# A change to a kernel

A Trainium2 kernel in Tile for eight cores. Each change is traced through the code before it is run; then its result is given, and at the end why.

## The inputs

From the reference program:

~~~python
D_MODEL = 1024
BATCH = 1
SEQ = 2048
DEPTH = 1
N_ATTN_HEADS = 8
N_KV_HEADS = 2
HEAD_DIM = 64
ATTN_WIDTH = N_ATTN_HEADS * HEAD_DIM
N_IDX_HEADS = 4
IDX_DIM = 64
TOPK_MAX = 256
Q_BLOCK = 128
NUM_BUCKETS = 32
MAX_DISTANCE = 128
SSD_D_INNER = D_MODEL // 2
SSD_HEAD_DIM = 64
SSD_N_HEADS = SSD_D_INNER // SSD_HEAD_DIM
SSD_N_GROUPS = 2
SSD_D_STATE = 128
CONV_WIDTH = 4
CHUNK = 128
CONV_DIM = SSD_D_INNER + 2 * SSD_N_GROUPS * SSD_D_STATE
D_FF = 4 * D_MODEL
MIX_WIDTH = ATTN_WIDTH + SSD_D_INNER
EPS = 1e-6
IN_SPLIT_SIZES = (ATTN_WIDTH, N_KV_HEADS * HEAD_DIM, N_KV_HEADS * HEAD_DIM,
                  N_IDX_HEADS * IDX_DIM, IDX_DIM, N_IDX_HEADS,
                  SSD_D_INNER, CONV_DIM, SSD_N_HEADS)
IN_PROJ_DIM = (ATTN_WIDTH + 4 * N_KV_HEADS * HEAD_DIM // 2 + N_IDX_HEADS * IDX_DIM
               + IDX_DIM + N_IDX_HEADS + SSD_D_INNER + CONV_DIM + SSD_N_HEADS)
kernel_name = "hymba_dsa_ssd_hybrid_layer"
_drawn_inputs = setup_float32
def setup_float32(seed: int = 0) -> dict:
    key = jax.random.key(0)
    ks = jax.random.split(key, 20)
    f32 = jnp.float32
    def gain(k, n):
        return 1.0 + 0.05 * jax.random.normal(k, (DEPTH, n), f32)
    dt0 = jnp.exp(jax.random.uniform(ks[9], (DEPTH, SSD_N_HEADS), f32)
                  * (math.log(0.1) - math.log(0.001)) + math.log(0.001))
    return {
        "x": jax.random.normal(ks[0], (BATCH, SEQ, D_MODEL), f32),
        "norm_pre_mix": gain(ks[1], D_MODEL),
        "norm_post_mix": gain(ks[2], D_MODEL),
        "norm_pre_mlp": gain(ks[3], D_MODEL),
        "norm_post_mlp": gain(ks[4], D_MODEL),
        "w_in": jax.random.normal(ks[5], (DEPTH, D_MODEL, IN_PROJ_DIM), f32) * D_MODEL ** -0.5,
        "k_idx_ln_w": gain(ks[6], IDX_DIM),
        "k_idx_ln_b": 0.02 * jax.random.normal(ks[7], (DEPTH, IDX_DIM), f32),
        "conv_w": jax.random.normal(ks[8], (DEPTH, CONV_WIDTH, CONV_DIM), f32) * CONV_WIDTH ** -0.5,
        "conv_b": 0.02 * jax.random.normal(ks[10], (DEPTH, CONV_DIM), f32),
        "dt_bias": dt0 + jnp.log(-jnp.expm1(-dt0)),
        "a_log": jnp.log(jax.random.uniform(ks[11], (DEPTH, SSD_N_HEADS), f32, 1.0, 16.0)),
        "d_skip": 1.0 + 0.1 * jax.random.normal(ks[12], (DEPTH, SSD_N_HEADS), f32),
        "ssd_norm_w": gain(ks[13], SSD_D_INNER),
        "w_out": jax.random.normal(ks[14], (DEPTH, MIX_WIDTH, D_MODEL), f32) * MIX_WIDTH ** -0.5,
        "w_mlp_up": jax.random.normal(ks[15], (DEPTH, D_MODEL, D_FF), f32) * D_MODEL ** -0.5,
        "w_mlp_down": jax.random.normal(ks[16], (DEPTH, D_FF, D_MODEL), f32) * D_FF ** -0.5,
        "rel_bias": 0.5 * jax.random.normal(ks[17], (NUM_BUCKETS, N_ATTN_HEADS), f32),
    }
def setup_float32(seed=0):
    import zlib
    import numpy as np
    out = dict(_drawn_inputs(seed))
    spreads = {}
    factors = {'k_idx_ln_w': 3.561, 'k_idx_ln_b': 7.267, 'conv_b': 2.802}
    for name, (base, spread) in spreads.items():
        noise = np.random.default_rng([zlib.crc32(name.encode()), seed]).standard_normal(out[name].shape)
        drawn = base * np.exp(spread * noise) if base else spread * noise
        out[name] = __import__('jax').numpy.asarray(drawn.astype(out[name].dtype))
    for name, factor in factors.items():
        out[name] = (out[name] * factor).astype(out[name].dtype)
    return out
def setup_inputs():
    return {k: jnp.asarray(v).astype(jnp.bfloat16) for k, v in setup_float32(0).items()}
~~~

## The kernel

This version passes the check below. Parts that the changes do not touch are left out, as marked.

~~~python
import math
import numpy as np
import ml_dtypes
import concourse.bass as bass
from concourse import mybir
BF = mybir.dt.bfloat16
F32 = mybir.dt.float32
F16 = mybir.dt.float16
I16 = mybir.dt.int16
AF = mybir.ActivationFunctionType
ALU = mybir.AluOpType
AX = mybir.AxisListType
GROUPS = [list(range(8))]
# ... lines 14 to 22 left out
OHW = 376
# ... lines 24 to 41 left out
def _mask():
# ... lines 43 to 45 left out
    lo = np.broadcast_to(-k * 2.0 ** -24, (8, 128, 1024))
    hi = np.where(k <= 8 * i + c, -(1024 + k) * 2.0 ** -24, -20000.0)
    return np.concatenate([lo, hi], 2).astype(np.float16)
def kernel(tc, ins, outs):
    nc = tc.nc
    V, S, G, T, Y = nc.vector, nc.scalar, nc.gpsimd, nc.tensor, nc.sync
# ... lines 52 to 55 left out
    le = (r[:, None] <= r[None, :]).astype(np.float32)
# ... lines 57 to 70 left out
    arena = es.enter_context(tc.sbuf_pool(name="arena", bufs=1))
    psum = es.enter_context(tc.psum_pool(name="psum", bufs=2))
    def big(shape, dt, name):
        return psum.tile(shape, dt, name=name, tag="big")
    def pa(shape, dt, name):
        return psum.tile(shape, dt, name=name, tag="a")
    def pcn(shape, dt, name):
        return psum.tile(shape, dt, name=name, tag="c")
    def ct(shape, dt, name):
        return const.tile(shape, dt, name=name, tag=name)
    W0, WO, RP = 0, 42240, 58624
    def at_off(shape, dt, name, off):
        return arena.tile(shape, dt, name=name, tag=name, offset=off)
# ... lines 84 to 88 left out
    def et(shape, dt, name, bufs=1, tag=None):
        return early.tile(shape, dt, name=name, tag=tag or name, bufs=bufs)
    def after(dma, x_):
        tc.add_manual_dep(dma.ins, x_.ins.name, mybir.DependencyInfo(mybir.DependencyClass.Sync, mybir.DependencyReason.DATA),
                          reason="transfer order")
        return dma
    xc = [at_off([128, 1024], BF, f"xc{i}", RP + 2048 * i) for i in range(2)]
    xs = [ct([128, 1024], BF, f"xs{i}") for i in range(2)]
    xh = at_off([3, 1024], BF, "xh", RP + 4096)
    w_in = ins["w_in"][0].rearrange("(k p) n -> p k n", p=128)
    offs = {}
    o = W0
    wt = {}
    for nm, a, b in (("I", 768, 1092), ("K", 512, 768), ("X", 1604, 2636), ("Q", 0, 512), ("Z", 1092, 1604)):
        wt[nm] = at_off([128, 8, b - a], BF, f"w_{nm}", o)
        offs[nm] = (a, b)
        o += (b - a) * 16
    assert o <= WO
    pcc = ct([128, NPC], BF, "pcc")
    cb = ct([128, 258], BF, "cb")
    cf = ct([128, 384], F32, "cf")
    mkc = at_off([128, 2048], F16, "mkc", RP + 26624)
    lnw = ct([128, 2], BF, "lnw")
# ... lines 112 to 117 stand in the diff
        S.dma_start(out=wpre[:], in_=ins["norm_pre_mix"][0].rearrange("(k p) -> p k", p=128))
    S.dma_start(out=wt["I"][:], in_=w_in[:, :, 768:1092])
    S.dma_start(out=cf[:], in_=cf_d[:])
    for i in range(2):
# ... lines 122 to 127 stand in the diff
        for hf in range(2):
            G.dma_start(out=lnw[64 * hf:64 * hf + 64, 0:1], in_=ins["k_idx_ln_w"][0].rearrange("(p o) -> p o", o=1))
            G.dma_start(out=lnw[64 * hf:64 * hf + 64, 1:2], in_=ins["k_idx_ln_b"][0].rearrange("(p o) -> p o", o=1))
    G.dma_start(out=lnrow[:, 0, :], in_=ins["k_idx_ln_w"][0].partition_broadcast(128))
    G.dma_start(out=lnrow[:, 1, :], in_=ins["k_idx_ln_b"][0].partition_broadcast(128))
    G.dma_start(out=rel[0:32, :], in_=ins["rel_bias"][:])
    Y.dma_start(out=wt["K"][:], in_=w_in[:, :, 512:768])
    Y.dma_start(out=mkc[:], in_=mk_d[bass.ds(pid, 1)].rearrange("c p n -> (c p) n"))
    identb, leb, hind = cb[:, 0:128], cb[:, 128:256], cb[:, 256:258]
    identf, lef, gtf = cf[:, 0:128], cf[:, 128:256], cf[:, 256:384]
    halosel, oh, cless = pcc[0:3, 0:3], pcc[0:33, 3:3 + OHW], pcc[:, 3 + OHW:]
    onef = ct([128, 128], F32, "onef")
    G.memset(onef[:], 1.0)
    epsc = ct([128, 1], F32, "epsc")
    V.memset(epsc[:], EPS)
    onec = ct([128, 1], F32, "onec")
    V.memset(onec[:], 1.0)
    zeroc = ct([128, 1], F32, "zeroc")
    V.memset(zeroc[:], 0.0)
    def rsqrt_mean(dst, ss, n, np_=128):
        S.activation(dst, ss, AF.Ln, bias=epsc[0:np_], scale=1.0 / n)
        S.activation(dst, dst, AF.Exp, bias=zeroc[0:np_], scale=-0.5)
    uc = et([128, 8, 260], BF, "uc")
    us = et([128, 8, 256], BF, "us")
    ss5 = ct([128, 5], F32, "ss5")
    rs5 = ct([128, 5], F32, "rs5")
    def norm_tile(idx, xt, np_=128):
        jk = at_off([128, 1024], BF, f"jk{idx}", RP + 6144 + 2048 * idx)
        if idx != 1:
            S.activation(jk[0:np_], xt[:], AF.Square, bias=zeroc[0:np_], accum_out=ss5[0:np_, idx:idx + 1])
        else:
            V.tensor_tensor_reduce(out=jk[0:np_], in0=xt[:], in1=xt[:], scale=1.0, scalar=0.0, op0=ALU.mult, op1=ALU.add,
# ... lines 160 to 171 stand in the diff
            inc = cc.remote_dma_broadcast_einops(dst, src, remote_sem=cc.sems[0], **{kind: pat})
            cc.wait_inc(cc.sems[0], inc, acquire=[dst])
    kif = et([128, 2, 2, 64], F32, "kif")
    kit = et([128, 256], BF, "kit")
    kiall = et([128, 8, 256], BF, "kiall")
    qit = et([128, 2, 256], BF, "qit")
    sqq = et([128, 2, 256], BF, "sqq")
    sdiag = et([128, 2, 4, 128], BF, "sdiag")
    kv = et([128, 512], BF, "kv")
    kvall = et([128, 8, 512], BF, "kvall")
    eb = ct([128, 8, 32], BF, "eb")
    qt = et([128, 4, 256], BF, "qt")
    xr = et([128, 8, 260], BF, "xr")
    dtr = et([128, 2, 8], F32, "dtr")
    R = [at_off([128, 4, 1024], BF, "R0", RP), at_off([128, 4, 2048], BF, "R1", RP + 8192)]
    key = [et([128, 1024], I16, "keyA"), et([128, 2048], I16, "keyB")]
    sw = []
    ET = mybir.EngineType
    def ki_proj(c2):
        ps = pcn([128, 64], F32, "kip")
        for kk in range(8):
            T.matmul(ps[:], lhsT=us[:, kk, 128 * c2:128 * c2 + 128], rhs=wt["I"][:, kk, 256:320], start=kk == 0, stop=kk == 7)
        st = ct([128, 6], F32, f"kst{c2}")
        mv = ct([128, 2], F32, f"kmv{c2}")
        V.bn_stats(out=st[:], in_=ps[:])
        V.bn_aggr(out=mv[:], in_=st[:])
        rsqrt_mean(mv[:, 1:2], mv[:, 1:2], 1)
        V.tensor_scalar(out=kif[:, c2], in0=ps[:].unsqueeze(1).to_broadcast([128, 2, 64]), scalar1=mv[:, 0:1], scalar2=mv[:, 1:2],
                        op0=ALU.subtract, op1=ALU.mult)
# ... lines 201 to 203 left out
        V.tensor_scalar(out=kit[:, 128 * c2:128 * c2 + 128], in0=pt[:], scalar1=lnw[:, 0:1], scalar2=lnw[:, 1:2], op0=ALU.mult, op1=ALU.add)
    def qi_proj(m):
        ps = pcn([128, 256], F32, "qip")
# ... lines 207 to 209 left out
        G.tensor_tensor(out=sqq[:, m, :], in0=qit[:, m, :], in1=qit[:, m, :], op=ALU.mult)
        return cp
    def wi_proj(a):
        ps = pcn([128, 8], F32, "wip")
# ... lines 214 to 218 left out
        V.tensor_tensor(out=ab[:], in0=sg[:], in1=ps[:, 0:4], op=ALU.mult)
        sw.append(ab)
        return ps, sg, ab
    def wi_scale(a, ps, sg, ab):
# ... lines 223 to 227 left out
        V.tensor_scalar(out=qn[:], in0=ps[:, 4:8], scalar1=1e-18, scalar2=None, op0=ALU.max)
        S.activation(qn[:], qn[:], AF.Ln, bias=zeroc[:])
        S.activation(qn[:], qn[:], AF.Exp, bias=zeroc[:], scale=0.5)
        V.tensor_tensor_reduce(out=jk4[:], in0=ab[:], in1=qn[:], scale=kb[:], scalar=0.0, op0=ALU.mult, op1=ALU.add, accum_out=den[:])
        V.tensor_scalar(out=den[:], in0=den[:], scalar1=1e-30, scalar2=8.0 / 8000.0, op0=ALU.max, op1=ALU.mult)
        V.reciprocal(den[:], den[:])
        sd = ct([128, 4], F32, f"sd{a}")
        V.tensor_scalar(out=sd[:], in0=sg[:], scalar1=den[:], scalar2=None, op0=ALU.mult)
        G.tensor_tensor(out=sdiag[:, a], in0=identb.unsqueeze(1).to_broadcast([128, 4, 128]),
                        in1=sd[:].unsqueeze(2).to_broadcast([128, 4, 128]), op=ALU.mult)
    def k_proj():
        ps = pcn([128, 256], F32, "kp")
        for kk in range(8):
            T.matmul(ps[:], lhsT=wt["K"][:, kk, 0:128], rhs=uc[:, kk, 3:259], start=kk == 0, stop=kk == 7)
        S.copy(kv[:, 0:256], ps[:])
    def v_proj():
        ps = pcn([128, 2, 128], F32, "vp")
        for c2 in range(2):
            for kk in range(8):
                T.matmul(ps[:, c2, :], lhsT=uc[:, kk, 3 + 128 * c2:131 + 128 * c2], rhs=wt["K"][:, kk, 128:256], start=kk == 0, stop=kk == 7)
        S.copy(kv[:, 256:512], ps[:].rearrange("p a b -> p (a b)"))
    def dt_proj(c2):
# ... lines 250 to 256 stand in the diff
            T.matmul(ps[:, 0:259], lhsT=wt["X"][:, kk, 128 * m:128 * m + 128], rhs=uc[:, kk, 0:259], start=kk == 0, stop=kk == 7)
        S.copy(xr[:, m, 0:259], ps[:, 0:259])
    def q_proj(r4):
        ps = pcn([128, 256], F32, "qp")
# ... lines 261 to 266 stand in the diff
        for q2 in range(2):
            cc = 2 * b + q2
            for h2 in range(2):
                hp = 64 * h2
                T.matmul(pss[h2][:, q2, :], lhsT=qit[hp:hp + 64, m, 128 * a:128 * a + 128],
                         rhs=kiv[hp:hp + 64, 64 * cc:64 * cc + 64, :], start=True, stop=True)
        for h2 in range(2):
            h = 2 * m + h2
            dst = R[a][:, h, 1024 * b:1024 * b + 1024]
            src = pss[h2][:].rearrange("p a b -> p (a b)")
            if h2 == 0:
                S.activation(dst, src, AF.Relu, bias=zeroc[:], scale=sw[a][:, h:h + 1])
            else:
                V.tensor_scalar(out=dst, in0=src, scalar1=sw[a][:, h:h + 1], scalar2=0.0, op0=ALU.mult, op1=ALU.max)
    def scores(a, ch):
        ps = pa([128, 512], F32, "scp")
        for h in range(4):
            T.matmul(ps[:], lhsT=sdiag[:, a, h, :], rhs=R[a][:, h, 512 * ch:512 * ch + 512], start=h == 0, stop=h == 3)
        kx = key[a][:, 512 * ch:512 * ch + 512]
        m0 = 512 * ch + 1024 * (1 - a)
        V.tensor_tensor(out=kx.bitcast(F16), in0=ps[:], in1=mkc[:, m0:m0 + 512], op=ALU.add)
# ... lines 288 to 297 stand in the diff
        gather(kiall[:], kit[:])
        kb2 = ct([128, 2], F32, "kb2")
        V.tensor_reduce(out=kb2[:], in_=lnrow[:], axis=AX.X, op=ALU.max, apply_absolute_value=True)
        kb = ct([128, 1], F32, "kb")
        V.tensor_reduce(out=kb[:], in_=kb2[:], axis=AX.X, op=ALU.add)
        qcp = qi_proj(1)
# ... lines 304 to 315 stand in the diff
            with nc.allow_non_contiguous_dma(reason="small vector"):
                Y.dma_start(out=t[:], in_=src)
            return t
        hrow = ct([128, 3, 8], BF, "hrow")
        for i, nm in enumerate(("dt_bias", "a_log", "d_skip")):
            Y.dma_start(out=hrow[:, i, :], in_=ins[nm][0].partition_broadcast(128))
        for kk in range(8):
            for g in range(2):
                Y.dma_start(out=wt["Q"][:, kk, :].rearrange("p (r g d) -> p r g d", r=4, g=2)[:, :, g, :],
                            in_=w_in[:, kk, 256 * g:256 * g + 256].rearrange("p (r d) -> p r d", r=4))
        convw = ct([128, 4, 8], BF, "convw")
        with nc.allow_non_contiguous_dma(reason="small vector"):
            for t4 in range(4):
                Y.dma_start(out=convw[:, t4, :], in_=ins["conv_w"][0, t4].rearrange("(m p) -> p m", p=128))
        convb = pvec("convb", ins["conv_b"][0].rearrange("(m p) -> p m", p=128), 8)
        Y.dma_start(out=wt["Z"][:], in_=w_in[:, :, 1092:1604])
        snw = pvec("snw", ins["ssd_norm_w"][0].rearrange("(m p) -> p m", p=128), 4)
        snwf = ct([128, 4], F32, "snwf")
        G.tensor_copy(out=snwf[:], in_=snw[:])
        dsk = ct([128, 4], BF, "dsk")
        for hf in range(2):
            with nc.allow_non_contiguous_dma(reason="small vector"):
                Y.dma_start(out=dsk[64 * hf:64 * hf + 64, :],
                            in_=ins["d_skip"][0].rearrange("(m two) -> two m", two=2)[hf].partition_broadcast(64))
        wpm = ct([128, 1024], BF, "wpm")
        wpl = ct([128, 1024], BF, "wpl")
        wpo = ct([128, 1024], BF, "wpo")
        Y.dma_start(out=wpm[:], in_=ins["norm_post_mix"][0].partition_broadcast(128))
        Y.dma_start(out=wpl[:], in_=ins["norm_pre_mlp"][0].partition_broadcast(128))
# ... lines 345 to 377 stand in the diff
    hit = [et([128, 1024 * (a + 1)], BF, f"hit{a}") for a in range(2)]
    for a in range(2):
        V.memset(cand[a][0][:], 0.0)
    def search(a, n):
        V.tensor_scalar(out=hit[a][:], in0=key[a][:], scalar1=cand[a][n % 2][:], scalar2=0.0, op0=ALU.is_ge, op1=ALU.add, accum_out=cnt[a][:])
# ... lines 383 to 389 stand in the diff
        if n >= LEAD:
            search(1, n - LEAD)
# ... lines 392 to 405 stand in the diff
    adt = et([128, 2, 8], F32, "adt")
    e1 = et([128, 2, 8], F32, "e1")
    r1 = et([128, 2, 8], F32, "r1")
    aneg = et([128, 8], F32, "aneg")
    e24 = et([128, 2, 24], F32, "e24")
    tot = et([128, 2, 8], F32, "tot")
    ssend = et([128, 528], BF, "ssend")
    yd = at_off([128, 2, 512], BF, "yd", W0)
    S0b = et([128, 512], BF, "S0b")
    adh = et([128, 2, 2, 8], BF, "adh")
    sall = at_off([128, 8, 528], BF, "sall", W0 + 4096)
    vaug = at_off([128, 16, 2, 192], BF, "vaug", W0 + 20736)
    P = {}
    po = RP
    for j in range(16):
        for g in range(2):
            P[g, j] = at_off([128, 4, 256 - 16 * j], BF, f"P{g}_{j}", po)
            po += 8 * (256 - 16 * j)
    def qk(j, g):
        Wj = 256 - 16 * j
        ps = big([128, 4, 256], F32, "sps")
        for b in range(2):
            T.matmul(ps[:, 2 * b:2 * b + 2, 0:Wj], lhsT=kvall[64 * g:64 * g + 64, j // 2, 128 * (j % 2):128 * (j % 2) + 128],
# ... lines 429 to 435 left out
    def qks(n):
        c = 0
        for _ in range(n):
            if qk_list:
                c += qk(*qk_list.pop(0))
        return c
# ... lines 442 to 444 left out
    xt = [et([128, 6, 128], BF, f"xt{c2}") for c2 in range(2)]
    def ssd_decay(c2):
        ps = pcn([128, 24], F32, "csp")
        T.matmul(ps[:, 0:8], lhsT=lef, rhs=adt[:, c2, :], start=True, stop=True)
        T.matmul(ps[:, 8:16], lhsT=gtf, rhs=adt[:, c2, :], start=True, stop=True)
        T.matmul(ps[:, 16:24], lhsT=onef[:], rhs=adt[:, c2, :], start=True, stop=True)
        S.activation(e24[:, c2, :], ps[:], AF.Exp, bias=zeroc[:])
        return S.copy(tot[:, c2, :], ps[:, 16:24])
    def ssd_x(c2):
        xtp = pcn([128, 6, 128], BF, "xtp")
        for m in range(6):
            T.transpose(xtp[:, m, :], xv[:, m, 128 * c2:128 * c2 + 128], identb)
        S.copy(xt[c2][:], xtp[:])
        G.tensor_tensor(out=Xt[c2][:], in0=xt[c2][:, 0:4, :].rearrange("p m (h d) -> p (m h) d", h=2),
                        in1=dt_[:, c2, :].unsqueeze(2).to_broadcast([128, 8, 64]), op=ALU.mult)
        G.tensor_tensor(out=Xd[c2][:], in0=Xt[c2][:], in1=e24[:, c2, 8:16].unsqueeze(2).to_broadcast([128, 8, 64]), op=ALU.mult)
    def ssd_cb(c2):
        cbm = et([128, 2, 128], BF, "cbm", bufs=2)
        cbs = et([128, 2, 128], BF, "cbs", bufs=2)
        ps = pcn([128, 2, 128], F32, "cbp")
        for g in range(2):
            T.matmul(ps[:, g, :], lhsT=xv[:, 4 + g, 128 * c2:128 * c2 + 128], rhs=xv[:, 6 + g, 128 * c2:128 * c2 + 128], start=True, stop=True)
        S.copy(cbs[:], ps[:])
        G.tensor_tensor(out=cbm[:], in0=cbs[:], in1=leb.unsqueeze(1).to_broadcast([128, 2, 128]), op=ALU.mult)
        return cbm
    def ssd_dr(c2, hh):
        dr = at_off([128, 2, 4, 128], BF, f"dr{c2}{hh}", WO + 4096 * c2 + 2048 * hh)
        for lo2 in range(2):
            G.tensor_tensor(out=dr[:, lo2], in0=leb.unsqueeze(1).to_broadcast([128, 4, 128]),
                            in1=adh[:, lo2, c2, 4 * hh:4 * hh + 4].unsqueeze(2).to_broadcast([128, 4, 128]), op=ALU.mult)
        return dr
    def ssd_l(c2, hh, dr):
        ps = pcn([128, 512], F32, "dfp")
        for lo2 in range(2):
            T.matmul(ps[:], lhsT=gtb[:], rhs=dr[:, lo2].rearrange("p a b -> p (a b)"), start=lo2 == 0, stop=lo2 == 1)
        S.activation(Lm[c2][:, 4 * hh:4 * hh + 4, :].rearrange("p a b -> p (a b)"), ps[:], AF.Exp, bias=zeroc[:])
    def ssd_m(c2, hh, cbm):
        G.tensor_tensor(out=Lm[c2][:, 4 * hh:4 * hh + 4, :], in0=Lm[c2][:, 4 * hh:4 * hh + 4, :],
                        in1=cbm[:, hh, :].unsqueeze(1).to_broadcast([128, 4, 128]), op=ALU.mult)
    def ssd_state(c2):
        sp = pcn([128, 512], F32, "sp")
        if c2 == 1:
            t0 = at_off([128, 8, 64], BF, "t0", W0 + 37120)
            G.tensor_tensor(out=t0[:], in0=S0b[:].rearrange("p (h d) -> p h d", h=8),
                            in1=e24[:, 1, 16:24].unsqueeze(2).to_broadcast([128, 8, 64]), op=ALU.mult)
            T.matmul(sp[:], lhsT=identb, rhs=t0[:].rearrange("p h d -> p (h d)"), start=True, stop=False)
        for g in range(2):
            T.matmul(sp[:, 256 * g:256 * g + 256], lhsT=xt[c2][:, 4 + g, :], rhs=Xd[c2][:, 4 * g:4 * g + 4, :], start=c2 == 0, stop=c2 == 0 or g == 1)
        S.copy(S0b[:] if c2 == 0 else ssend[:, 0:512], sp[:])
    def ssd_y(c2):
        yp = pcn([128, 512], F32, "yp")
        for m in range(4):
            T.matmul(yp[:, 128 * m:128 * m + 128], lhsT=xv[:, m, 128 * c2:128 * c2 + 128], rhs=ddg[:, m, :], start=True, stop=False)
            for h2 in range(2):
# ... lines 499 to 603 stand in the diff
            jk = et([128, 256], BF, "yjk", bufs=2)
# ... lines 605 to 644 stand in the diff
        return late.tile(shape, dt, name=name, tag=tag or name, bufs=bufs)
    wu_src = ins["w_mlp_up"][0].rearrange("(k p) n -> p k n", p=128)
    wd_src = ins["w_mlp_down"][0].rearrange("(m p) n -> p m n", p=128)
    wu = [at_off([128, 8, 1024], BF, f"wu{i}", W0 + 16384 * i) for i in range(2)] + [lt([128, 8, 1024], BF, f"wu{i}") for i in (2, 3)]
    wd = [at_off([128, 4, 1024], BF, "wd0", W0 + 32768)] + [at_off([128, 4, 1024], BF, f"wd{i}", RP + 8192 * (i - 1)) for i in range(1, 5)] + \
         [at_off([128, 4, 1024], BF, f"wd{i}", WO + 8192 * (i - 5)) for i in (5, 6)] + [lt([128, 4, 1024], BF, "wd7")]
    def after_y(ins_):
        tc.add_manual_dep(ins_.ins, ycopy.ins.name, mybir.DependencyInfo(mybir.DependencyClass.Sync, mybir.DependencyReason.DATA),
                          reason="weights behind the exchange")
    for i in range(4):
        after_y(Y.dma_start(out=wu[i][:], in_=wu_src[:, :, 1024 * i:1024 * i + 1024]))
    for i in range(8):
        after_y(Y.dma_start(out=wd[i][:], in_=wd_src[:, 4 * i:4 * i + 4, :]))
# ... lines 658 to 660 left out
    for a in range(2):
        mp = big([128, 2, 512], F32, "mixp")
        for hf in range(2):
            for kt in range(8):
                if kt < 4:
                    lw = yT[:, kt, 128 * a:128 * a + 128]
# ... lines 667 to 677 left out
        V.scalar_tensor_tensor(out=h1[a][:], in0=mpf, scalar=c1, in1=wpm[:], op0=ALU.mult, op1=ALU.mult)
        V.tensor_tensor(out=h1[a][:], in0=h1[a][:], in1=xs[a][:], op=ALU.add)
# ... lines 680 to 683 left out
        V.scalar_tensor_tensor(out=u2[:], in0=h1[a][:], scalar=c2_, in1=wpl[:], op0=ALU.mult, op1=ALU.mult)
# ... lines 685 to 701 left out
    for a in range(2):
# ... lines 703 to 712 left out
        np_ = 1 if a == 0 else 4
        w_ = 1024 // np_
        obs = []
        for pc in range(np_):
            sl = slice(w_ * pc, w_ * pc + w_)
            o1 = lt([128, w_], F32, f"o1{a}", bufs=2 if a else 1)
            V.scalar_tensor_tensor(out=o1[:], in0=dpf[:, sl], scalar=c1, in1=wpo[:, sl], op0=ALU.mult, op1=ALU.mult)
            ob = lt([128, w_], BF, f"ob{a}{pc}")
# ... lines 721 to 723 left out
        with tc.collective(replica_groups=GROUPS, shared_outs=[gat[:]], sems=np_) as cc:
            incs = [cc.remote_dma_broadcast_einops(gvs[pc], obs[pc][:], remote_sem=cc.sems[pc], repeat="R p f -> S p R f") for pc in range(np_)]
            for pc in range(np_):
                cc.wait_inc(cc.sems[pc], incs[pc], acquire=[gvs[pc]])
# ... lines 728 to 730 left out
~~~

## The check

Each version is built for the chip and then run in the instruction-level simulator with its race detector on. The run must end, and the outputs must be finite and agree with the reference within bounds. A version can fail by a data race, a semaphore race, a deadlock, NaN or inf, wrong values, a read of memory that it has not written, or a refusal by the build. The simulator fills memory that was never written with NaN and refuses most reads of bytes that still belong to an earlier tile. Tile gives a tile its slot at its first write; tiles of one tag take their slots in the order in which the code first writes them, while other ready work may be reordered; a deadlock over slots is found when the kernel is built.

## Change 1, to the kernel above

~~~diff
--- before.py
+++ after.py
@@ -112,6 +112,7 @@
     lnrow = ct([128, 2, 64], BF, "lnrow")
     rel = ct([33, 8], BF, "rel")
     wpre = ct([128, 8], BF, "wpre")
+    wprow = at_off([128, 1024], BF, "wprow", RP + 30720)
     V.memset(rel[32:33, :], -30000.0)
     S.dma_start(out=cb[:], in_=cb_d[:])
     with nc.allow_non_contiguous_dma(reason="small vector"):
@@ -122,6 +123,7 @@
         Y.dma_start(out=xs[i][:], in_=xsv[bass.ds(pid, 1), 128 * i:128 * (i + 1), :].rearrange("c t d -> (c t) d"))
     for i in range(2):
         Y.dma_start(out=xc[i][:], in_=xcv_[bass.ds(pid, 1), 128 * i:128 * (i + 1), :].rearrange("c t d -> (c t) d"))
+    Y.dma_start(out=wprow[:], in_=ins["norm_pre_mix"][0].partition_broadcast(128))
     Y.dma_start(out=pcc[:], in_=pc_d[bass.ds(pid, 1)].rearrange("c p n -> (c p) n"))
     Y.dma_start(out=xh[:], in_=xcv_[bass.ds((pid + 7) % 8, 1), 253:256, :].rearrange("c t d -> (c t) d"))
     with nc.allow_non_contiguous_dma(reason="small vector"):
@@ -160,12 +162,18 @@
                                    accum_out=ss5[0:np_, idx:idx + 1])
         rsqrt_mean(rs5[0:np_, idx:idx + 1], ss5[0:np_, idx:idx + 1], 1024, np_)
         xn = at_off([128, 1024], BF, f"xn{idx}", RP + 16384 + 2048 * idx)
-        V.tensor_scalar(out=xn[0:np_], in0=xt[:], scalar1=rs5[0:np_, idx:idx + 1], scalar2=None, op0=ALU.mult)
+        if idx < 2:
+            V.tensor_scalar(out=xn[0:np_], in0=xt[:], scalar1=rs5[0:np_, idx:idx + 1], scalar2=None, op0=ALU.mult)
+        else:
+            V.scalar_tensor_tensor(out=xn[0:np_], in0=xt[:], scalar=rs5[0:np_, idx:idx + 1], in1=wprow[0:np_], op0=ALU.mult, op1=ALU.mult)
         return xn
-    def tr_tile(xn, dst):
+    def tr_tile(xn, dst, gain=True):
         ps = pa([128, 8, 128], BF, "trp")
         for kk in range(8):
             T.transpose(ps[:, kk, :], xn[:, 128 * kk:128 * kk + 128], identb)
+        if not gain:
+            S.copy(dst, ps[:])
+            return
         V.tensor_tensor(out=dst, in0=ps[:], in1=wpre[:].unsqueeze(2).to_broadcast([128, 8, 128]), op=ALU.mult)
     def gather(dst, src, pat="R p f -> S p R f", kind="repeat"):
         with tc.collective(replica_groups=GROUPS, shared_outs=[dst], sems=1) as cc:
@@ -250,7 +258,7 @@
         ps = pcn([128, 8], F32, "dtp")
         for kk in range(8):
             T.matmul(ps[:], lhsT=uc[:, kk, 3 + 128 * c2:131 + 128 * c2], rhs=wt["X"][:, kk, 1024:1032], start=kk == 0, stop=kk == 7)
-        V.tensor_tensor(out=dtr[:, c2, :], in0=ps[:], in1=hrow[:, 0, :], op=ALU.add)
+        dtps.append(ps)
     def x_proj(m):
         ps = pcn([128, 260], F32, "xbp")
         for kk in range(8):
@@ -261,6 +269,7 @@
         for kk in range(8):
             T.matmul(ps[:], lhsT=wt["Q"][:, kk, 128 * r4:128 * r4 + 128], rhs=us[:, kk, :], start=kk == 0, stop=kk == 7)
         S.copy(qt[:, r4, :], ps[:])
+    dtps = []
     kiv = kiall[:].rearrange("p r i -> p i r")
     def dots(a, m, b):
         pss = [big([128, 2, 512], F32, "dots") for _ in range(2)]
@@ -288,10 +297,12 @@
         tt = et([128, 512], I16, "flip", bufs=2)
         V.tensor_scalar(out=tt[:], in0=kx, scalar1=0.0, scalar2=32767.0, op0=ALU.is_lt, op1=ALU.mult)
         V.tensor_tensor(out=kx, in0=kx, in1=tt[:], op=ALU.bitwise_xor)
+    xnt = [norm_tile(0, xs[0]), norm_tile(1, xs[1])]
     with tc.manual_schedule(engines={ET.PE}):
         for i in range(2):
-            tr_tile(norm_tile(i, xs[i]), us[:, :, 128 * i:128 * i + 128])
+            tr_tile(xnt[i], us[:, :, 128 * i:128 * i + 128])
             ki_proj(i)
+        xnt = [norm_tile(2, xc[0]), norm_tile(3, xc[1])]
         qi_proj(0)
         ki_tr(0)
         ki_tr(1)
@@ -304,12 +315,10 @@
         w0 = wi_proj(0)
         w1 = wi_proj(1)
         for i in range(2):
-            tr_tile(norm_tile(2 + i, xc[i]), uc[:, :, 3 + 128 * i:131 + 128 * i])
+            tr_tile(xnt[i], uc[:, :, 3 + 128 * i:131 + 128 * i], gain=False)
         xnh = norm_tile(4, xh, 3)
         wi_scale(0, *w0)
         wi_scale(1, *w1)
-        k_proj()
-        v_proj()
         after(Y.dma_start(out=wt["X"][:], in_=w_in[:, :, 1604:2636]), qcp)
         def pvec(name, src, n):
             t = ct([128, n], BF, name)
@@ -345,33 +354,27 @@
         Y.dma_start(out=wpo[:], in_=ins["norm_post_mlp"][0].partition_broadcast(128))
         dots(0, 0, 0)
         dots(0, 1, 0)
+        k_proj()
         dots(1, 0, 0)
         scores(0, 0)
         dots(1, 1, 0)
         scores(0, 1)
+        v_proj()
         gather(kvall[:], kv[:])
         dots(1, 0, 1)
         scores(1, 0)
         dots(1, 1, 1)
         scores(1, 1)
-        psh = pa([128, 8, 3], F32, "haloP")
+        psh = pcn([128, 8, 3], F32, "haloP")
         for kk in range(8):
             T.matmul(psh[:, kk, :], lhsT=xnh[0:3, 128 * kk:128 * kk + 128], rhs=halosel, start=True, stop=True)
-        V.tensor_tensor(out=uc[:, :, 0:3], in0=psh[:], in1=wpre[:].unsqueeze(2).to_broadcast([128, 8, 3]), op=ALU.mult)
+        S.copy(uc[:, :, 0:3], psh[:])
         dt_proj(0)
         dt_proj(1)
-        x_proj(0)
-        x_proj(1)
+        x_proj(4)
         scores(1, 2)
+        x_proj(6)
         scores(1, 3)
-        ps = pa([128, 32, 8], F32, "ebp")
-        for i2 in range(32):
-            T.matmul(ps[:, i2, :], lhsT=oh[:, 248 - 8 * i2:376 - 8 * i2], rhs=rel[:], start=True, stop=True)
-        S.activation(eb[:], ps[:].rearrange("p i h -> p h i"), AF.Identity, bias=zeroc[:], scale=8.0)
-        for m in range(2, 8):
-            x_proj(m)
-        for r4 in range(4):
-            q_proj(r4)
     cand = [[ct([128, 1], F32, f"cand{a}{z}") for z in range(2)] for a in range(2)]
     cnt = [ct([128, 1], F32, f"cnt{a}") for a in range(2)]
     gst = [ct([128, 1], F32, f"gst{a}") for a in range(2)]
@@ -383,7 +386,7 @@
         V.tensor_scalar(out=gst[a][:], in0=cnt[a][:], scalar1=255.5, scalar2=float(32768 >> n), op0=ALU.is_ge, op1=ALU.mult)
         half = float((32768 >> n) // 2) if n < 15 else 1.0
         V.scalar_tensor_tensor(out=cand[a][(n + 1) % 2][:], in0=gst[a][:], scalar=-half, in1=cand[a][n % 2][:], op0=ALU.add, op1=ALU.add)
-    LEAD = 4
+    LEAD = 5
     for n in range(16 + LEAD):
         if n < 16:
             search(0, n)
@@ -392,14 +395,6 @@
         if n == 15:
             V.tensor_scalar(out=hit[0][:], in0=key[0][:], scalar1=cand[0][0][:], scalar2=None, op0=ALU.is_ge)
     V.tensor_scalar(out=hit[1][:], in0=key[1][:], scalar1=cand[1][0][:], scalar2=None, op0=ALU.is_ge)
-    dcv = et([128, 8, 4, 128], BF, "dcv")
-    for m in range(8):
-        G.tensor_tensor(out=dcv[:, m], in0=identb.unsqueeze(1).to_broadcast([128, 4, 128]),
-                        in1=convw[:, :, m:m + 1].to_broadcast([128, 4, 128]), op=ALU.mult)
-    gtb = et([128, 128], BF, "gtb")
-    G.tensor_copy(out=gtb[:], in_=gtf)
-    ddg = et([128, 4, 128], BF, "ddg")
-    G.tensor_tensor(out=ddg[:], in0=identb.unsqueeze(1).to_broadcast([128, 4, 128]), in1=dsk[:].unsqueeze(2).to_broadcast([128, 4, 128]), op=ALU.mult)
     xv = et([128, 8, 256], BF, "xv")
     zs = et([128, 2, 512], BF, "zs")
     dt_ = et([128, 2, 8], F32, "dt")
@@ -499,105 +494,94 @@
                 h = 2 * m + h2
                 T.matmul(yp[:, 64 * h:64 * h + 64], lhsT=Lm[c2][:, h, :], rhs=Xt[c2][:, h, :], start=False, stop=h2 == 1)
         S.copy(yd[:, c2, :], yp[:])
-    S.activation(e1[:], dtr[:], AF.Abs, bias=zeroc[:])
-    S.activation(e1[:], e1[:], AF.Exp, bias=zeroc[:], scale=-1.0)
-    S.activation(e1[:], e1[:], AF.Ln, bias=onec[:])
-    S.activation(r1[:], dtr[:], AF.Relu, bias=zeroc[:])
-    S.activation(aneg[:], hrow[:, 1, :], AF.Exp, bias=zeroc[:])
-    G.tensor_tensor(out=dt_[:], in0=r1[:], in1=e1[:], op=ALU.add)
-    G.tensor_scalar(out=aneg[:], in0=aneg[:], scalar1=-1.0, scalar2=None, op0=ALU.mult)
-    G.tensor_tensor(out=adt[:], in0=dt_[:], in1=aneg[:].unsqueeze(1).to_broadcast([128, 2, 8]), op=ALU.mult)
-    G.tensor_copy(out=adh[:, 0], in_=adt[:])
-    G.tensor_tensor(out=adh[:, 1], in0=adt[:], in1=adh[:, 0], op=ALU.subtract)
-    ssd_decay(0)
-    le = ssd_decay(1)
-    drs = [[ssd_dr(c2, hh) for hh in range(2)] for c2 in range(2)]
-    with tc.issue_after(le.ins):
-        sl = S.preload_act_table_set("silu_and_others")
-    ia = tc.issue_after(sl.ins)
-    ia.__enter__()
-    for m in (4, 6, 5, 7, 0, 1, 2, 3):
+    dcv = et([128, 8, 4, 128], BF, "dcv")
+    gtb = et([128, 128], BF, "gtb")
+    ddg = et([128, 4, 128], BF, "ddg")
+    mkf = [et([128, 8 * (a + 1), 128], BF, f"mk{a}") for a in range(2)]
+    atn = ct([128, 4, 256], BF, "atn")
+    def conv_diag(m):
+        G.tensor_tensor(out=dcv[:, m], in0=identb.unsqueeze(1).to_broadcast([128, 4, 128]),
+                        in1=convw[:, :, m:m + 1].to_broadcast([128, 4, 128]), op=ALU.mult)
+    def conv(m):
         ps = pcn([128, 256], F32, "cvp")
         for t4 in range(4):
             T.matmul(ps[:], lhsT=dcv[:, m, t4, :], rhs=xr[:, m, t4:t4 + 256], start=t4 == 0, stop=t4 == 3)
-        act = S.activation(xv[:, m, :], ps[:], AF.Silu, bias=convb[:, m:m + 1])
-    for c2 in range(2):
+        S.activation(xv[:, m, :], ps[:], AF.Silu, bias=convb[:, m:m + 1])
+    def gate(c2):
         ps = pcn([128, 512], F32, "zp")
         for kk in range(8):
             T.matmul(ps[:], lhsT=uc[:, kk, 3 + 128 * c2:131 + 128 * c2], rhs=wt["Z"][:, kk, :], start=kk == 0, stop=kk == 7)
-        act = S.activation(zs[:, c2, :], ps[:], AF.Silu, bias=zeroc[:])
-    ia.__exit__(None, None, None)
-    with tc.issue_after(act.ins):
-        nl = S.preload_act_table_set("natural_log_exp_and_others")
-    ia = tc.issue_after(nl.ins)
-    ia.__enter__()
-    cbm = [ssd_cb(0), ssd_cb(1)]
-    ssd_x(0)
-    ssd_x(1)
-    for c2 in range(2):
-        for hh in range(2):
-            ssd_l(c2, hh, drs[c2][hh])
-    ssd_state(0)
-    ssd_state(1)
+        S.activation(zs[:, c2, :], ps[:], AF.Silu, bias=zeroc[:])
+    def mask_t(a, b8):
+        ps = pa([128, 8, 128], BF, "mkp")
+        for j in range(8):
+            T.transpose(ps[:, j, :], hit[a][:, 1024 * b8 + 128 * j:1024 * b8 + 128 * j + 128], identb)
+        S.copy(mkf[a][:, 8 * b8:8 * b8 + 8, :], ps[:])
+    def span(a, j):
+        c0 = max(0, 16 * j - 128 * a)
+        return c0, 128 * a + c0 - 16 * j, 128 - c0
+    def masked(E, a, g, j):
+        c0, lo, n = span(a, j)
+        E.tensor_tensor(out=P[g, j][:, :, lo:lo + n], in0=P[g, j][:, :, lo:lo + n],
+                        in1=mkf[a][:, j, c0:128].unsqueeze(1).to_broadcast([128, 4, n]), op=ALU.mult)
+    def pv(a, g):
+        nj = 8 * (a + 1)
+        O = pa([128, 2, 2, 128], F32, f"O{a}")
+        for b in range(2):
+            for j in range(nj):
+                c0, lo, n = span(a, j)
+                T.matmul(O[:, b, :, c0:128], lhsT=vaug[:, j, g, 64 - 64 * b:192 - 64 * b],
+                         rhs=P[g, j][:, b::2, lo:lo + n], start=j == 0, stop=j == nj - 1)
+        return O
+    def normalise(a, g, O):
+        for b in range(2):
+            rc = et([128, 2, 128], F32, "rc", bufs=2)
+            ob, db = 64 * b, 64 - 64 * b
+            S.activation(rc[ob:ob + 64], O[db:db + 64, b], AF.Ln, bias=zeroc[ob:ob + 64])
+            S.activation(rc[ob:ob + 64], rc[ob:ob + 64], AF.Exp, bias=zeroc[ob:ob + 64], scale=-1.0)
+            V.tensor_tensor(out=atn[ob:ob + 64, 2 * g:2 * g + 2, 128 * a:128 * a + 128], in0=O[ob:ob + 64, b], in1=rc[ob:ob + 64], op=ALU.mult)
+    lda = et([128, 8, 8], F32, "lda")
+    suf = et([128, 8, 8], F32, "suf")
+    sufe = et([128, 8, 8], BF, "sufe")
+    sw8 = at_off([128, 8, 512], BF, "sw8", W0 + 12544)
     tsum = et([128, 8], F32, "tsum")
-    G.tensor_tensor(out=tsum[:], in0=tot[:, 0, :], in1=tot[:, 1, :], op=ALU.add)
-    G.tensor_copy(out=ssend[:, 512:520], in_=tsum[:])
-    G.tensor_tensor(out=ssend[:, 520:528], in0=tsum[:], in1=ssend[:, 512:520], op=ALU.subtract)
-    gather(sall[:], ssend[:])
-    for c2 in range(2):
-        for hh in range(2):
-            ssd_m(c2, hh, cbm[c2])
-    qks(8)
-    ssd_y(0)
-    ssd_y(1)
-    qks(99)
-    wout = at_off([128, 8, 1024], BF, "wout", WO)
-    Y.dma_start(out=wout[:], in_=ins["w_out"][0].rearrange("(k p) n -> p k n", p=128))
-    mkf = [et([128, 8 * (a + 1), 128], BF, f"mk{a}") for a in range(2)]
-    for a in range(2):
-        for b8 in range(a + 1):
-            ps = pa([128, 8, 128], BF, "mkp")
-            for j in range(8):
-                T.transpose(ps[:, j, :], hit[a][:, 1024 * b8 + 128 * j:1024 * b8 + 128 * j + 128], identb)
-            S.copy(mkf[a][:, 8 * b8:8 * b8 + 8, :], ps[:])
-    G.memset(vaug[:, :, :, 0:64], 1.0)
-    G.memset(vaug[:, :, :, 128:192], 1.0)
-    V.tensor_copy(vaug[:].rearrange("p (r c) g d -> p r (c g) d", r=8)[:, :, :, 64:128],
-                  kvall[:, :, 256:512].rearrange("p r (q d) -> p r q d", q=4))
-    lda = et([128, 8, 8], F32, "lda")
-    G.tensor_tensor(out=lda[:], in0=sall[:, :, 512:520], in1=sall[:, :, 520:528], op=ALU.add)
-    G.tensor_tensor(out=lda[:], in0=lda[:], in1=cless.unsqueeze(2).to_broadcast([128, 8, 8]), op=ALU.mult)
-    suf = et([128, 8, 8], F32, "suf")
-    G.memset(suf[:, 7, :], 0.0)
-    for c in range(6, -1, -1):
-        G.tensor_tensor(out=suf[:, c, :], in0=suf[:, c + 1, :], in1=lda[:, c + 1, :], op=ALU.add)
-    sufe = et([128, 8, 8], BF, "sufe")
-    S.activation(suf[:], suf[:], AF.Exp, bias=zeroc[:])
-    G.tensor_tensor(out=sufe[:], in0=suf[:], in1=cless.unsqueeze(2).to_broadcast([128, 8, 8]), op=ALU.mult)
-    sw8 = at_off([128, 8, 512], BF, "sw8", W0 + 12544)
-    for c in range(8):
-        (V if c % 2 else G).tensor_tensor(out=sw8[:, c, :].rearrange("p (h d) -> p h d", h=8), in0=sall[:, c, 0:512].rearrange("p (h d) -> p h d", h=8),
-                        in1=sufe[:, c, :].unsqueeze(2).to_broadcast([128, 8, 64]), op=ALU.mult)
-    sip = pcn([128, 512], F32, "sip")
-    for c in range(8):
-        T.matmul(sip[:], lhsT=identb, rhs=sw8[:, c, :], start=c == 0, stop=c == 7)
     Sib = [et([128, 512], BF, f"Sib{i}") for i in range(2)]
-    S.copy(Sib[0][:], sip[:])
-    t1 = at_off([128, 8, 64], BF, "t1", W0 + 37120)
-    G.tensor_tensor(out=t1[:], in0=Sib[0][:].rearrange("p (h d) -> p h d", h=8), in1=e24[:, 0, 16:24].unsqueeze(2).to_broadcast([128, 8, 64]), op=ALU.mult)
-    G.tensor_tensor(out=Sib[1][:], in0=t1[:].rearrange("p h d -> p (h d)"), in1=S0b[:], op=ALU.add)
     ysend = et([128, 8, 128], BF, "ysend")
     yrecv = ct([128, 8, 128], BF, "yrecv")
     yT = ct([128, 4, 256], BF, "yT")
-    for c2 in range(2):
+    def state_decay():
+        G.tensor_tensor(out=lda[:], in0=sall[:, :, 512:520], in1=sall[:, :, 520:528], op=ALU.add)
+        G.tensor_tensor(out=lda[:], in0=lda[:], in1=cless.unsqueeze(2).to_broadcast([128, 8, 8]), op=ALU.mult)
+        G.memset(suf[:, 7, :], 0.0)
+        for c in range(6, -1, -1):
+            G.tensor_tensor(out=suf[:, c, :], in0=suf[:, c + 1, :], in1=lda[:, c + 1, :], op=ALU.add)
+        S.activation(suf[:], suf[:], AF.Exp, bias=zeroc[:])
+        G.tensor_tensor(out=sufe[:], in0=suf[:], in1=cless.unsqueeze(2).to_broadcast([128, 8, 8]), op=ALU.mult)
+    sip = []
+    def state_in(c):
+        G.tensor_tensor(out=sw8[:, c, :].rearrange("p (h d) -> p h d", h=8), in0=sall[:, c, 0:512].rearrange("p (h d) -> p h d", h=8),
+                        in1=sufe[:, c, :].unsqueeze(2).to_broadcast([128, 8, 64]), op=ALU.mult)
+        if c == 0:
+            sip.append(pcn([128, 512], F32, "sip"))
+        T.matmul(sip[0][:], lhsT=identb, rhs=sw8[:, c, :], start=c == 0, stop=c == 7)
+    def state_out():
+        S.copy(Sib[0][:], sip[0][:])
+        t1 = at_off([128, 8, 64], BF, "t1", W0 + 37120)
+        G.tensor_tensor(out=t1[:], in0=Sib[0][:].rearrange("p (h d) -> p h d", h=8), in1=e24[:, 0, 16:24].unsqueeze(2).to_broadcast([128, 8, 64]), op=ALU.mult)
+        G.tensor_tensor(out=Sib[1][:], in0=t1[:].rearrange("p h d -> p (h d)"), in1=S0b[:], op=ALU.add)
+    def y_mix(c2):
         yo = pcn([128, 512], F32, "yo")
         for g in range(2):
             T.matmul(yo[:, 256 * g:256 * g + 256], lhsT=xv[:, 6 + g, 128 * c2:128 * c2 + 128], rhs=Sib[c2][:, 256 * g:256 * g + 256], start=True, stop=True)
-        y1 = at_off([128, 8, 64], BF, f"y1{c2}", W0 + 39168)
-        V.tensor_tensor(out=y1[:], in0=yo[:].rearrange("p (h d) -> p h d", h=8), in1=e24[:, c2, 0:8].unsqueeze(2).to_broadcast([128, 8, 64]), op=ALU.mult)
+        yoc = et([128, 512], BF, "yoc")
+        S.copy(yoc[:], yo[:])
+        y1 = at_off([128, 8, 64], F32, f"y1{c2}", W0 + 38144 + 2048 * c2)
+        G.tensor_tensor(out=y1[:], in0=yoc[:].rearrange("p (h d) -> p h d", h=8), in1=e24[:, c2, 0:8].unsqueeze(2).to_broadcast([128, 8, 64]), op=ALU.mult)
         y1f = y1[:].rearrange("p h d -> p (h d)")
-        V.tensor_tensor(out=y1f, in0=y1f, in1=yd[:, c2, :], op=ALU.add)
-        V.tensor_tensor(out=y1f, in0=y1f, in1=zs[:, c2, :], op=ALU.mult)
+        G.tensor_tensor(out=y1f, in0=y1f, in1=yd[:, c2, :], op=ALU.add)
+        G.tensor_tensor(out=y1f, in0=y1f, in1=zs[:, c2, :], op=ALU.mult)
+        return y1f
+    def y_norm(c2, y1f):
         sg2 = ct([128, 2], F32, f"sg2{c2}")
         yn = et([128, 512], BF, "yn", bufs=2)
         for g in range(2):
@@ -605,40 +589,112 @@
             S.activation(jk[:], y1f[:, 256 * g:256 * g + 256], AF.Square, bias=zeroc[:], accum_out=sg2[:, g:g + 1])
         rsqrt_mean(sg2[:], sg2[:], 256)
         for g in range(2):
-            V.tensor_scalar(out=yn[:, 256 * g:256 * g + 256], in0=y1f[:, 256 * g:256 * g + 256], scalar1=sg2[:, g:g + 1], scalar2=None, op0=ALU.mult)
+            S.activation(yn[:, 256 * g:256 * g + 256], y1f[:, 256 * g:256 * g + 256], AF.Copy, scale=sg2[:, g:g + 1])
         ytp = pcn([128, 4, 128], BF, "ytp")
         for m in range(4):
             T.transpose(ytp[:, m, :], yn[:, 128 * m:128 * m + 128], identb)
         for m in range(4):
             S.activation(ysend[:, :, 32 * m + 16 * c2:32 * m + 16 * c2 + 16].rearrange("p s i -> p i s"),
                          ytp[:, m, :].rearrange("p (i s) -> p i s", s=8), AF.Copy, scale=snwf[:, m:m + 1])
-    gather(yrecv[:], ysend[:], pat="R P S F -> S P R F", kind="rearrange")
-    ycopy = G.tensor_copy(out=yT[:].rearrange("p m (r i) -> p r m i", r=8), in_=yrecv[:].rearrange("p r (m i) -> p r m i", m=4))
-    atn = ct([128, 4, 256], BF, "atn")
-    for a in range(2):
-        nj = 8 * (a + 1)
+    with tc.manual_schedule(engines={ET.PE, ET.Activation, ET.Pool}):
+        for m in (4, 6, 5, 7):
+            conv_diag(m)
+        x_proj(5)
+        x_proj(7)
+        for c2 in range(2):
+            S.activation(dtr[:, c2, :], dtps[c2][:], AF.Identity, bias=zeroc[:])
+        G.tensor_tensor(out=dtr[:], in0=dtr[:], in1=hrow[:, 0:1, :].to_broadcast([128, 2, 8]), op=ALU.add)
+        S.activation(e1[:], dtr[:], AF.Abs, bias=zeroc[:])
+        S.activation(e1[:], e1[:], AF.Exp, bias=zeroc[:], scale=-1.0)
+        S.activation(e1[:], e1[:], AF.Ln, bias=onec[:])
+        S.activation(r1[:], dtr[:], AF.Relu, bias=zeroc[:])
+        S.activation(aneg[:], hrow[:, 1, :], AF.Exp, bias=zeroc[:])
+        G.tensor_tensor(out=dt_[:], in0=r1[:], in1=e1[:], op=ALU.add)
+        G.tensor_scalar(out=aneg[:], in0=aneg[:], scalar1=-1.0, scalar2=None, op0=ALU.mult)
+        G.tensor_tensor(out=adt[:], in0=dt_[:], in1=aneg[:].unsqueeze(1).to_broadcast([128, 2, 8]), op=ALU.mult)
+        G.tensor_copy(out=adh[:, 0], in_=adt[:])
+        G.tensor_tensor(out=adh[:, 1], in0=adt[:], in1=adh[:, 0], op=ALU.subtract)
+        for m in (0, 1, 2, 3):
+            conv_diag(m)
+        G.tensor_copy(out=gtb[:], in_=gtf)
+        for m in (0, 1):
+            x_proj(m)
+        ps = pcn([128, 32, 8], F32, "ebp")
+        for i2 in range(32):
+            T.matmul(ps[:, i2, :], lhsT=oh[:, 248 - 8 * i2:376 - 8 * i2], rhs=rel[:], start=True, stop=True)
+        S.activation(eb[:], ps[:].rearrange("p i h -> p h i"), AF.Identity, bias=zeroc[:], scale=8.0)
+        for m in (2, 3):
+            x_proj(m)
+        ssd_decay(0)
+        ssd_decay(1)
+        drs = [[ssd_dr(c2, hh) for hh in range(2)] for c2 in range(2)]
+        S.preload_act_table_set("silu_and_others")
+        for m in (4, 6, 5, 7, 0, 1, 2, 3):
+            conv(m)
+        for c2 in range(2):
+            gate(c2)
+        for r4 in range(4):
+            q_proj(r4)
+        S.preload_act_table_set("natural_log_exp_and_others")
+        cbm = [ssd_cb(0), ssd_cb(1)]
+        ssd_x(0)
+        ssd_x(1)
+        ssd_l(0, 0, drs[0][0])
+        ssd_l(0, 1, drs[0][1])
+        ssd_state(0)
+        ssd_l(1, 0, drs[1][0])
+        ssd_l(1, 1, drs[1][1])
+        qks(2)
+        ssd_state(1)
+        G.tensor_tensor(out=tsum[:], in0=tot[:, 0, :], in1=tot[:, 1, :], op=ALU.add)
+        G.tensor_copy(out=ssend[:, 512:520], in_=tsum[:])
+        G.tensor_tensor(out=ssend[:, 520:528], in0=tsum[:], in1=ssend[:, 512:520], op=ALU.subtract)
+        with tc.collective(replica_groups=GROUPS, shared_outs=[sall[:]], sems=1) as cc:
+            inc = cc.remote_dma_broadcast_einops(sall[:], ssend[:], remote_sem=cc.sems[0], repeat="R p f -> S p R f")
+            for c2 in range(2):
+                for hh in range(2):
+                    ssd_m(c2, hh, cbm[c2])
+            G.tensor_tensor(out=ddg[:], in0=identb.unsqueeze(1).to_broadcast([128, 4, 128]), in1=dsk[:].unsqueeze(2).to_broadcast([128, 4, 128]), op=ALU.mult)
+            cc.wait_inc(cc.sems[0], inc, acquire=[sall[:]])
+        qks(6)
+        ssd_y(0)
+        ssd_y(1)
+        state_decay()
+        qks(2)
+        for c in range(8):
+            state_in(c)
+            qks(1)
+        state_out()
+        qks(4)
+        y1 = [y_mix(0)]
+        qks(3)
+        y1.append(y_mix(1))
+        qks(2)
+        y_norm(0, y1[0])
+        qks(2)
+        y_norm(1, y1[1])
+        with tc.collective(replica_groups=GROUPS, shared_outs=[yrecv[:]], sems=1) as cc:
+            inc = cc.remote_dma_broadcast_einops(yrecv[:], ysend[:], remote_sem=cc.sems[0], rearrange="R P S F -> S P R F")
+            G.memset(vaug[:, :, :, 0:64], 1.0)
+            G.memset(vaug[:, :, :, 128:192], 1.0)
+            cc.wait_inc(cc.sems[0], inc, acquire=[yrecv[:]])
+        qks(99)
+        ycopy = G.tensor_copy(out=yT[:].rearrange("p m (r i) -> p r m i", r=8), in_=yrecv[:].rearrange("p r (m i) -> p r m i", m=4))
+        wout = at_off([128, 8, 1024], BF, "wout", WO)
+        Y.dma_start(out=wout[:], in_=ins["w_out"][0].rearrange("(k p) n -> p k n", p=128))
+        V.tensor_copy(vaug[:].rearrange("p (r c) g d -> p r (c g) d", r=8)[:, :, :, 64:128],
+                      kvall[:, :, 256:512].rearrange("p r (q d) -> p r q d", q=4))
+        mask_t(0, 0)
         for g in range(2):
-            for j in range(nj):
-                c0 = max(0, 16 * j - 128 * a)
-                lo = 128 * a + c0 - 16 * j
-                n = 128 - c0
-                V.tensor_tensor(out=P[g, j][:, :, lo:lo + n], in0=P[g, j][:, :, lo:lo + n],
-                                in1=mkf[a][:, j, c0:128].unsqueeze(1).to_broadcast([128, 4, n]), op=ALU.mult)
-            O = pa([128, 2, 2, 128], F32, f"O{a}")
-            for b in range(2):
-                for j in range(nj):
-                    c0 = max(0, 16 * j - 128 * a)
-                    lo = 128 * a + c0 - 16 * j
-                    n = 128 - c0
-                    T.matmul(O[:, b, :, c0:128], lhsT=vaug[:, j, g, 64 - 64 * b:192 - 64 * b],
-                             rhs=P[g, j][:, b::2, lo:lo + n], start=j == 0, stop=j == nj - 1)
-            for b in range(2):
-                rc = et([128, 2, 128], F32, "rc", bufs=2)
-                ob, db = 64 * b, 64 - 64 * b
-                S.activation(rc[ob:ob + 64], O[db:db + 64, b], AF.Ln, bias=zeroc[ob:ob + 64])
-                S.activation(rc[ob:ob + 64], rc[ob:ob + 64], AF.Exp, bias=zeroc[ob:ob + 64], scale=-1.0)
-                V.tensor_tensor(out=atn[ob:ob + 64, 2 * g:2 * g + 2, 128 * a:128 * a + 128], in0=O[ob:ob + 64, b], in1=rc[ob:ob + 64], op=ALU.mult)
-    ia.__exit__(None, None, None)
+            for j in range(8):
+                masked(G, 0, g, j)
+            normalise(0, g, pv(0, g))
+        mask_t(1, 0)
+        mask_t(1, 1)
+        for g in range(2):
+            for j in range(16):
+                masked(G if j in (3, 7, 11) else V, 1, g, j)
+            normalise(1, g, pv(1, g))
     early_cm.__exit__(None, None, None)
     late = es.enter_context(tc.sbuf_pool(name="late", bufs=1, reuse_waits="tile"))
     def lt(shape, dt, name, bufs=1, tag=None):
~~~

### Trace

1. The diff, hunk by hunk.
 - `wprow`: new arena tile, 2048 bytes at RP+30720, with a DMA on Y.
 - `norm_tile`: for idx 2..4 the gain row is multiplied in before the transpose; `tr_tile(gain=False)` evacuates with `S.copy`.
 - `dt_proj`: keeps its PSUM tile (tag "c") in `dtps`; the bias add moves later, to Pool.
 - Norm calls are hoisted; `k_proj` and `v_proj` move between dots; `haloP` moves from tag "a" to tag "c".
 - Projections `x_proj(5,7,0..3)`, `ebp` and `q_proj` leave the first manual block for the second.
 - `LEAD` goes from 4 to 5.
 - The tail becomes one `manual_schedule` over PE, Activation and Pool, with helper functions. `y1` becomes F32 at W0+38144+2048*c2, `yoc` is new, and two collectives are opened with work inside.

2. Arena bytes of `wprow`. `mkc` is [128, 2048] F16, 4096 bytes at RP+26624, ending at RP+30720, so `wprow` starts exactly there and ends at RP+32768. `xn4` is at RP+16384+8192 = RP+24576, ending at RP+26624. `R1` is at RP+8192 with 4*2048*2 = 16384 bytes, ending at RP+24576. `jk4` ends at RP+6144+8192+2048 = RP+16384. `wprow` overlaps none of these early tiles. Later `P` tiles cover it: sum over j of 2*8*(256-16j) = 16*(4096-1920) = 34816 bytes, RP to RP+34816. The old version already reached that end, so the arena does not grow here. The `P` tiles are written after `wprow`'s last read, by Tile's release dependency. Closed on bytes.

3. Who reads `wprow`: `in1=wprow[0:np_]` for idx 2, 3 and 4, filled by `partition_broadcast(128)`. For xh, np_=3 and all operands start at partition 0. The column order of `w_in` rows is k*128+p and `wpre` uses the same "(k p)"; `wprow` column 128*kk+p matches the transposed partition. Gain is applied once on the uc path; halo uses `xnh` with gain and `S.copy`. us keeps `gain=True`. Rounding is similar. Closed.

4. `xnt` is rebound. The first list holds tiles 0 and 1; the loop reads `xnt[i]` for i=0,1, then rebinding happens inside the block before the second loop. `norm_tile` emits ACT and DVE work only, with no PE instruction. Could hoisting both norms trouble slots? `jk{idx}` and `xn{idx}` have distinct names and offsets: jk0 RP+6144, jk1 +8192, jk2 +10240, jk3 +12288. But R0 is RP..RP+8192 and R1 starts at RP+8192; these are written by dots, after qi and the `kiall` gather. `jk0` covers RP+6144..8192, `xh` RP+4096..6144, xc RP..4096. dots(0,0,0) writes R0 over xc and xh, and norm_tile(4) reads xh; that call is before dots in code order. Closed by `xnh = norm_tile(4, xh, 3)` preceding `dots(0, 0, 0)`.
 `xnh` survives until `haloP`: xn4 at RP+24576 is just past R1. Closed.

5. Could PE order of the first block deadlock over tag "c" (bufs=2)? `dt_proj(0)` and `dt_proj(1)` each take a c slot and are not released until `S.activation(dtr[:, c2, :], dtps[c2][:], ...)`, in the second block. Between them the code writes c tiles: `x_proj(4)`, `x_proj(6)` (first block) and `x_proj(5)`, `x_proj(7)` (second block, before the dtr copies). With two c slots both held by dtps, x_proj(4) needs the slot of dtps[0]. Its releaser is the ACT copy of dtps[0].

6. Is the ACT copy able to run before x_proj(4)? In the first block only PE is manually ordered: `engines={ET.PE}`. In the second, ACT is ordered as written: x_proj(5)'s `S.copy(xr[:, 5, ...])`, x_proj(7)'s, then the dtr activations. ACT copy 5 waits for the x_proj(5) matmuls; the code order of first writes in tag "c" puts these after x_proj(4). x_proj(4) waits for a c slot, whose freeing waits for dtr copy 0, which in ACT order follows copy 5. That is a cycle: x_proj(4) → dtr copy 0 → S.copy(xr 5) → x_proj(5) matmul → x_proj(4).

7. Does the premise of two c slots hold? `psum = es.enter_context(tc.psum_pool(name="psum", bufs=2))` and `pcn` passes `tag="c"` with no bufs of its own. Banks check it: "big" is [128,2,512] F32, 4 KiB, 2 banks, times 2 is 4; "a" is 2 KiB times 2 is 2; "c" is 2 times 1 bank is 2; total 8, the whole PSUM that the Trainium skill's PSUM page gives. A third c slot has no bank. The count of two holds.

8. Could both dtp tiles share one slot, or be released early? Each `dt_proj` call makes a fresh `pcn([128, 8], F32, "dtp")` in tag "c"; the second is another tile with another first write. A release depends on all accessors, and the copies in the second block are accessors: `S.activation(dtr[:, c2, :], dtps[c2][:], AF.Identity, ...)`. No other reader exists; the old `V.tensor_tensor(out=dtr...)` line was removed. So neither slot is free before these copies.

9. Could tag order help? Tiles of a tag are first written in code order: haloP, dtp0, dtp1, xbp(4), xbp(6), xbp(5), xbp(7). xbp(4) is the third after haloP, which itself frees by `S.copy(uc[:, :, 0:3], psh[:])`. dtp0 takes one slot, dtp1 the other. xbp(4) must wait for dtp0's release. Correction to step 6: the cycle rests on ACT order as written in the second block. If that list were free, dtr copy 0 could run right after dtp0 and the block would move on.

10. Does the manual schedule name ACT for these copies? `with tc.manual_schedule(engines={ET.PE, ET.Activation, ET.Pool}):` encloses both `x_proj(5)` with its `S.copy(xr[:, m, 0:259], ps[:, 0:259])` and, after it, the `for c2 in range(2): S.activation(dtr...)`. So the ACT sequence there is copy 5, copy 7, dtr 0, dtr 1. No dtr copy may precede copy 5. PE in the first block has x_proj(4), then scores(1,2), x_proj(6), scores(1,3); the order of first writes in tag "c" puts x_proj(4) and x_proj(6) before x_proj(5). The cycle is closed by printed lines.

11. Remaining places, briefly.
 - `y1` tiles: sw8 ends at W0+12544+8192 = 20736, where vaug starts; vaug is 16*2*192*2 = 12288, ending at 33024. t0 and t1 are at W0+37120..38144. y1 0 is 38144..40192, y1 1 is 40192..42240 = WO. They fit without overlap.
 - Pool operands: `yoc` is copied to SBUF by ACT, `dtr` likewise, so Pool reads no PSUM. `masked(G,...)` uses SBUF only.
 - `S.activation(rc[ob..], O[db..])` is the old line.
 - `ssd_dr` tiles sit at WO..WO+8192; `wout` takes WO after them.
 - In the `pv` rewrite for a=1, `span(1, j)` gives c0=0 for j≤8, and for j=15 c0=112, lo=0, n=16. This matches the old formulas.
 - `state_in` allocates `sip` in tag "c" at c=0 and holds one slot until `state_out`; interleaved `qks(1)` uses "big", so that holding is harmless.
 - `LEAD = 5`: range(21), the last search(1, 15). Fine.

12. Weighing. The first failure is the slot cycle of tag "c": two `dtp` tiles hold both slots while `x_proj(4)`, ahead of `x_proj(5)` in the tag's order of first writes, needs one, and their only releases stand behind `x_proj(5)`'s copy in ACT order. It depends on no timing, so it is met on every schedule, when the kernel is built. The other places checked show no fault. The forecast is a deadlock found by the build.

Verdict before the run: it deadlocks (chance of passing: 6 in 100).

### Result

The version deadlocked.

~~~text
concourse.bass_interp.DeadlockException: Deadlock detected!
Tile xbp_558 (needed by I-559, InstMatmult from kernel.py::265) is waiting for a slot of tag 'c' of pool 'psum' (bufs=2); all of that tag's slots are held by dtp_540, dtp_549.
Tile vaug_721 (needed by I-1421, InstTensorCopy from kernel.py::685) is waiting for a slot of tag 'vaug' (without tag= or offset=, a tile's tag is its name) of pool 'arena' (bufs=1); live tiles on the bytes of that tag's free slots: w_Q_117, w_X_116.
If the tiles on a line above must be live at the same time, raise bufs= for their tag or give some of them another tag.
If tiles on the same bytes must be live at the same time, give one of them other bytes, for example with offset= or a larger ring window.
Core 0, ins I-560, InstMatmult from kernel.py::265 deadlocked waiting for instruction I-559, InstMatmult from kernel.py::265 to start in instruction I-560
Core 0, ins I-561, InstMatmult from kernel.py::265 deadlocked waiting for instruction I-560, InstMatmult from kernel.py::265 to start in instruction I-561
Core 0, ins I-567, InstTensorCopy from kernel.py::266 deadlocked waiting for instruction I-566, InstMatmult from kernel.py::265 to complete in instruction I-567
Core 0, ins I-569, InstMatmult from kernel.py::293 deadlocked waiting for instruction I-566, InstMatmult from kernel.py::265 to start in instruction I-569
Core 0, ins I-570, InstMatmult from kernel.py::293 deadlocked waiting for instruction I-569, InstMatmult from kernels/tile
~~~

## Trying a fix

Steps 5, 6 and 10 found it: dtp_540 and dtp_549 hold both 'c' slots that xbp_558 needs. The vaug_721 line follows, as stalled projections keep w_Q_117 and w_X_116 live; the message is cut. Evacuation inside `dt_proj`, where ACT is unordered, frees both slots; Pool keeps the bias add.

~~~diff
--- before.py
+++ after.py
@@ -259,5 +259,5 @@
         for kk in range(8):
             T.matmul(ps[:], lhsT=uc[:, kk, 3 + 128 * c2:131 + 128 * c2], rhs=wt["X"][:, kk, 1024:1032], start=kk == 0, stop=kk == 7)
-        dtps.append(ps)
+        S.activation(dtr[:, c2, :], ps[:], AF.Identity, bias=zeroc[:])
     def x_proj(m):
         ps = pcn([128, 260], F32, "xbp")
@@ -270,5 +270,4 @@
             T.matmul(ps[:], lhsT=wt["Q"][:, kk, 128 * r4:128 * r4 + 128], rhs=us[:, kk, :], start=kk == 0, stop=kk == 7)
         S.copy(qt[:, r4, :], ps[:])
-    dtps = []
     kiv = kiall[:].rearrange("p r i -> p i r")
     def dots(a, m, b):
@@ -602,6 +601,4 @@
         x_proj(5)
         x_proj(7)
-        for c2 in range(2):
-            S.activation(dtr[:, c2, :], dtps[c2][:], AF.Identity, bias=zeroc[:])
         G.tensor_tensor(out=dtr[:], in0=dtr[:], in1=hrow[:, 0:1, :].to_broadcast([128, 2, 8]), op=ALU.add)
         S.activation(e1[:], dtr[:], AF.Abs, bias=zeroc[:])
~~~

Each dtp tile is now read by an ACT instruction that needs only its own matmuls, so `x_proj(4)` gets a slot and the later projections release `w_X` and `w_Q`. No tile or byte is added. In the second block `sip` holds one 'c' slot while `qks` uses 'big', which is harmless. The left-out body of `qk` and the new three-engine order could still hide a second fault; a pass is likely. Chance of passing: 83 in 100.

The patched version passed the check.

The pass confirms that reading both `dtp` tiles in `dt_proj` frees tag 'c' and that the check finds no second fault; the patched version was not run on a chip. The patch cures the fault and adds no order. It gives up only the fixed place of the two `dtr` copies in the second block's ACT order; the bias add stays on Pool. Placing the copies before `x_proj(5)` there is another candidate, untested.

## Why change 1 failed

A slot is released only after all readers of its tile, so a reader that is placed by hand behind later work keeps the slot until that work is done. The rule comes from the slot behaviour that the message shows, with the code's order. Before the change, `V.tensor_tensor(out=dtr[:, c2, :], in0=ps[:], ...)` read each tile in `dt_proj`, in a block that orders only PE.

On a chip. The build stops while the instructions are being ordered, so no program exists and nothing reaches a chip.

The trace in hindsight. Steps 5 to 10 decided it. Step 7's count of two slots is confirmed by the message; its bank count (4 + 2 + 2 = 8) and step 8's single reader rest on the printed code. The result agrees with step 10's reading that ACT keeps its written order in the second block, though the printed part of the message shows no line for the `dtr` copies. Steps 2, 3, 4 and 11, on arena bytes, the gain row and the tail, were not settled by the failing build. The patched version keeps those parts and passed, as a whole and not part by part. Step 4 is wrong in one detail: `dots(0, 0, 0)` writes only heads 0 and 1 of `R0`, the bytes of `xc`, and it is `dots(0, 1, 0)` that writes the bytes of `xh`; the `R0` tile takes all of these bytes at its first write, so the step's conclusion stays. Step 11's remark on `qks(1)` rests partly on left-out lines of `qk`. The trace missed that `vaug` would also wait, a consequence and not a second cause: the patch leaves `vaug` alone and that wait is gone.

To carry over. When the reader of a PSUM tile is moved into a later block that orders its engine by hand, count the tiles of that tag first written before the reader and check that none of them that must wait for the held slot has to be finished before the reader may run.
